# A change to a kernel

A Trainium2 kernel in Tile. Each change is traced through the code before it is run; then its result is given, and at the end why.

## The inputs

From the reference program:

~~~python
D_MODEL = 1024
BATCH = 1
SEQ = 1024
DEPTH = 2
CTX_LEN = 256
GRID_W = 64
HEAD_DIM = 64
D_MIX = D_MODEL
D_LRU = D_MIX // 2
LRU_BLOCKS = D_LRU // HEAD_DIM
LRU_BLOCK = D_LRU // LRU_BLOCKS
LRU_CONV_W = 4
LRU_PAD = (2, 1)
LRU_C = 8.0
GA_HEADS = D_MIX // 4 // HEAD_DIM
GA_KV = GA_HEADS // 2
WA_HEADS = D_MIX // 4 // HEAD_DIM
WA_KV = WA_HEADS // 2
WINDOW = 128
Q_BLOCK = 128
D_FF = 2816
FFN_CONV_W = 3
FFN_PAD = (1, 1)
ROPE_BASE = 10000.0
EPS = 1e-6
NEG_INF = -1e30
ATTN_SCALE = HEAD_DIM ** -0.5
IN_SPLITS = (D_LRU, D_LRU, GA_HEADS * HEAD_DIM, GA_KV * HEAD_DIM, GA_KV * HEAD_DIM,
             WA_HEADS * HEAD_DIM, WA_KV * HEAD_DIM, WA_KV * HEAD_DIM)
D_IN = sum(IN_SPLITS)
kernel_name = "hymba_style_rglru_gqa_swa_convffn_dit"
_drawn_inputs = setup_inputs
def setup_inputs(seed: int = 0) -> dict:
    key = jax.random.key(seed)
    ks = jax.random.split(key, 26)
    f32 = jnp.float32
    def nrm(k, shape, s):
        return jax.random.normal(k, shape, f32) * s
    u = jax.random.uniform(ks[12], (DEPTH, 2, D_LRU), f32, 0.9, 0.999)
    a0 = u ** (1.0 / LRU_C)
    lam = jnp.log(a0) - jnp.log1p(-a0)
    return {
        "x": nrm(ks[0], (BATCH, SEQ, D_MODEL), 1.0),
        "c": nrm(ks[1], (BATCH, D_MODEL), 1.0),
        "ctx": nrm(ks[2], (BATCH, CTX_LEN, D_MODEL), 1.0),
        "c_ctx": nrm(ks[3], (D_MODEL,), 1.0),
        "w_mod": nrm(ks[4], (DEPTH, D_MODEL, 6 * D_MODEL), 0.5 * D_MODEL ** -0.5),
        "b_mod": nrm(ks[5], (DEPTH, 6 * D_MODEL), 0.02),
        "norm1_g": 1.0 + nrm(ks[6], (DEPTH, D_MODEL), 0.05),
        "w_in": nrm(ks[7], (DEPTH, D_MODEL, D_IN), D_MODEL ** -0.5),
        "lru_conv_w": nrm(ks[8], (DEPTH, LRU_CONV_W, D_LRU), LRU_CONV_W ** -0.5),
        "lru_conv_b": nrm(ks[9], (DEPTH, D_LRU), 0.01),
        "lru_w_a": nrm(ks[10], (DEPTH, 2, LRU_BLOCKS, LRU_BLOCK, LRU_BLOCK), LRU_BLOCK ** -0.5),
        "lru_b_a": nrm(ks[11], (DEPTH, 2, D_LRU), 0.01),
        "lru_w_x": nrm(ks[13], (DEPTH, 2, LRU_BLOCKS, LRU_BLOCK, LRU_BLOCK), LRU_BLOCK ** -0.5),
        "lru_b_x": nrm(ks[14], (DEPTH, 2, D_LRU), 0.01),
        "lru_lam": lam,
        "ga_q_norm_g": 1.0 + nrm(ks[15], (DEPTH, HEAD_DIM), 0.05),
        "ga_k_norm_g": 1.0 + nrm(ks[16], (DEPTH, HEAD_DIM), 0.05),
        "wa_sink": nrm(ks[17], (DEPTH, WA_HEADS), 0.5),
        "w_out": nrm(ks[18], (DEPTH, D_MIX, D_MODEL), D_MIX ** -0.5),
        "norm2_g": 1.0 + nrm(ks[19], (DEPTH, D_MODEL), 0.05),
        "w_up": nrm(ks[20], (DEPTH, D_MODEL, 2 * D_FF), D_MODEL ** -0.5),
        "ffn_conv_w": nrm(ks[21], (DEPTH, FFN_CONV_W, 2 * D_FF), FFN_CONV_W ** -0.5),
        "ffn_conv_b": nrm(ks[22], (DEPTH, 2 * D_FF), 0.01),
        "w_down": nrm(ks[23], (DEPTH, D_FF, D_MODEL), D_FF ** -0.5),
        "final_norm_g": 1.0 + nrm(ks[24], (D_MODEL,), 0.05),
    }
def setup_inputs(seed=0):
    import zlib
    import numpy as np
    out = dict(_drawn_inputs(seed))
    spreads = {}
    factors = {'lru_b_a': 45.345,
     'lru_b_x': 24.375,
     'ga_q_norm_g': 8.0,
     'ga_k_norm_g': 8.0,
     'wa_sink': 64.0,
     'norm2_g': 3.007,
     'ffn_conv_b': 8.0}
    for name, (base, spread) in spreads.items():
        noise = np.random.default_rng([zlib.crc32(name.encode()), seed]).standard_normal(out[name].shape)
        drawn = base * np.exp(spread * noise) if base else spread * noise
        out[name] = jnp.asarray(drawn.astype(out[name].dtype))
    for name, factor in factors.items():
        out[name] = (out[name] * factor).astype(out[name].dtype)
    return out
~~~

## The kernel

This version passes the check below. Parts that the changes do not touch are left out, as marked.

~~~python
import math
from contextlib import ExitStack
import numpy as np
import concourse.bass as bass
import concourse.tile as tile
from concourse import mybir
F32 = mybir.dt.float32
F32R = mybir.dt.float32r
BF16 = mybir.dt.bfloat16
AF = mybir.ActivationFunctionType
OP = mybir.AluOpType
AX = mybir.AxisListType
P = 128
D = 1024
KT = D // P
SEQ = 1024
CTX = 256
TOK = SEQ + CTX
DEPTH = 2
HD = 64
DFF = 2816
NH = DFF // P
EPS = 1e-6
CHUNKS = {"c": (0, CTX), "A": (CTX, 512), "B": (CTX + 512, 512), "B0": (CTX + 512, 256), "B1": (CTX + 768, 256)}
PAD = 1288
PC, PL = 2, 260
NROW = 116
O_N1, O_N2, O_CW, O_CB, O_BA, O_BX, O_LAM, O_BM, O_FG = 0, 8, 16, 32, 36, 44, 52, 60, 108
SB0 = 16640
SB_END = 229368
class Region:
    def __init__(self, b, base, size):
        self.b, self.base, self.size, self.at = b, base, size, 0
    def take(self, name, shape, dtype=F32):
        t = self.b.sb(name, shape, dtype, self.base + self.at)
        n = int(np.prod(shape[1:])) * (2 if dtype == BF16 else 4)
        self.at += (n + 31) // 32 * 32
        assert self.at <= self.size, (name, self.at, self.size)
        return t
class Builder:
    def __init__(self, tc, io):
        self.tc, self.nc, self.io = tc, tc.nc, io
        self.n = 0
        self.ps_i = {}
    def sb(self, name, shape, dtype, off):
        self.n += 1
        return self.nc.alloc_sbuf_tensor_at(f"{name}_{self.n}", list(shape), dtype, offset=off).ap()
    def bank(self, ring):
        i = self.ps_i.get(ring, 0)
        self.ps_i[ring] = i + 1
        return self.banks[ring[i % len(ring)]]
    def act(self, out, in_, func=AF.Copy, **kw):
        return self.nc.scalar.activation(out, in_, func, **kw)
    def mm(self, out, lhsT, rhs, start, stop):
        return self.nc.tensor.matmul(out, lhsT, rhs, start=start, stop=stop)
    def tr(self, out, in_, n=P):
        return self.nc.tensor.transpose(out, in_, self.ident[:n, :n])
    def stt(self, out, in0, scalar, in1, op0, op1, eng=None):
        return (eng or self.nc.vector).scalar_tensor_tensor(out, in0, scalar, in1, op0=op0, op1=op1)
    def split(self, hi, lo, src, pool_lo=False):
        self.act(hi, src)
        if pool_lo:
            self.nc.gpsimd.tensor_tensor(lo, src, hi.bitcast(F32), op=OP.subtract)
        else:
            self.nc.vector.tensor_sub(lo, src, hi.bitcast(F32))
    def gemm(self, out, terms):
        n = len(terms) * 3
        i = 0
        for (wh, wl), (xh, xl) in terms:
            for a, b in ((wh, xh), (wh, xl), (wl, xh)):
                self.mm(out, a, b, i == 0, i == n - 1)
                i += 1
    def layout(self):
        at = SB0
        def reg(size):
            nonlocal at
            r = Region(self, at, size)
            at += size
            return r
        self.rc = reg(15840)
        self.A0 = at; at += 40 * 2048
        self.H0 = at; at += 8 * 5120
# ... lines 83 to 89 left out
    def wslot(self, off=None):
        if off is None:
            off = self.W0 + (self.w_i % 6) * 4096
            self.w_i += 1
        return self.sb("w", [P, 1024], F32R, off)
    def rawslot(self):
        t = self.sb("raw", [P, 1024], F32, self.R0 + (self.r_i % 2) * 4096)
        self.r_i += 1
        return t
    def weight(self, src, kk, n, offs=(None, None), pool_lo=True):
        raw = self.rawslot()
        self.nc.sync.dma_start(raw.rearrange("p (k n) -> p k n", k=kk), src)
        hi, lo = self.wslot(offs[0]), self.wslot(offs[1])
        self.split(hi, lo, raw, pool_lo=pool_lo)
        return hi.rearrange("p (k n) -> p k n", k=kk), lo.rearrange("p (k n) -> p k n", k=kk)
    def xtile(self, k, ch):
        if ch == "c":
            t = self.sb("ac", [P, 2, CTX], F32R, self.A0 + (32 + k) * 2048)
            return t[:, 0], t[:, 1]
        i = (0 if ch == "A" else 16) + 2 * k
        return tuple(self.sb("a", [P, 512], F32R, self.A0 + (i + j) * 2048) for j in range(2))
    def xlo(self, k, ch):
        if ch == "c":
            return self.A0 + (32 + k) * 2048 + 1024
        return self.A0 + ((0 if ch == "A" else 16) + 2 * k + 1) * 2048
    def new_x(self, chunks):
        return {ch: [self.xtile(k, ch) for k in range(KT)] for ch in chunks}
    def constants(self):
        nc, io, rc = self.nc, self.io, self.rc
        cst = self.sb("cst", [P, 516 + 128], F32, self.X0)
        nc.sync.dma_start(cst, io["cst"])
        self.ident = rc.take("ident", [P, P])
        nc.vector.tensor_copy(self.ident, cst[:, 0:128])
        self.identb = rc.take("identb", [P, P], BF16)
        nc.vector.tensor_copy(self.identb, cst[:, 0:128])
        self.masks = rc.take("masks", [P, 4, P], BF16)
        nc.vector.tensor_copy(self.masks.rearrange("p a b -> p (a b)"), cst[:, 128:640])
        self.bm = rc.take("bm", [P, 4])
        nc.vector.tensor_copy(self.bm, cst[:, 640:644])
        self.ones = rc.take("ones", [P, 1])
        nc.vector.memset(self.ones, 1.0)
        self.epsc = rc.take("epsc", [P, 1])
        nc.vector.memset(self.epsc, EPS)
        self.rope_at = rc.base + rc.at
        rc.take("rope", [P, 8, 2, HD])
        self.pcol = [rc.take("pcol", [P, NROW]) for _ in range(DEPTH)]
        self.fcol = [rc.take("fcol", [P, 4, 44]) for _ in range(DEPTH)]
        self.mod = [rc.take("mod", [P, 6, 2, KT]) for _ in range(DEPTH)]
        self.gs = [rc.take("gs", [P, 2, 2, KT]) for _ in range(DEPTH)]
        self.cond = rc.take("cond", [P, KT, 32])
        self.lcol = rc.take("lcol", [P, DEPTH, 4, 8])
        self.qkg = [rc.take("qkg", [P, 2, HD]) for _ in range(DEPTH)]
        self.sink = [rc.take("sink", [P, 4]) for _ in range(DEPTH)]
        self.small = [rc.take("small", [P, 60]) for _ in range(4)]
        self.mt = [rc.take("mt", [P, 32]) for _ in range(3)]
    def load_x(self, ch):
        nc, io = self.nc, self.io
        c0, n = CHUNKS[ch]
        src = io["ctx"][0] if ch == "c" else io["x"][0, c0 - CTX:c0 - CTX + n]
        o = self.A0 + {"A": 24, "B": 16, "c": 32}[ch] * 2048
        toks = []
        for b in range(n // P):
            t = self.sb("xt", [P, D], F32, o + b * 4096)
            nc.sync.dma_start(t, src[b * P:(b + 1) * P, :])
            toks.append(t)
        for k in range(KT):
            ps = self.bank((0, 1, 2, 3) if ch == "A" else (4, 5))
            for b, t in enumerate(toks):
                self.tr(ps[:, b * P:(b + 1) * P], t[:, k * P:(k + 1) * P])
            dst = self.h[k][:, c0:c0 + n]
            if k % 2:
                nc.vector.tensor_copy(dst, ps[:, :n])
            else:
                self.act(dst, ps[:, :n])
    def htiles(self):
        return [self.sb("h", [P, TOK], F32, self.H0 + k * 5120) for k in range(KT)]
    def load_rope(self):
        self.rope = self.sb("rope", [P, 8, 2, HD], F32, self.rope_at)
        self.nc.sync.dma_start(self.rope.rearrange("p t a d -> p t (a d)"),
                               self.io["rope"].rearrange("(t p) d -> p t d", p=P))
    def params_early(self):
        nc, io = self.nc, self.io
        craw = self.sb("craw", [16, P], F32, self.X0 + 4096)
        nc.sync.dma_start(craw[0:8], io["c"][0].rearrange("(k p) -> k p", p=P))
        nc.sync.dma_start(craw[8:16], io["c_ctx"].rearrange("(k p) -> k p", p=P))
        ps = self.bank((6,))
        self.tr(ps[:, :16], craw, 16)
        nc.vector.memset(self.cond, 0.0)
        self.act(self.cond[:, :, 0:2], ps[:, :16].rearrange("p (c k) -> p k c", c=2), AF.Silu)
    def params_load(self, l, o):
        nc, io = self.nc, self.io
        ra = self.sb("ra", [NROW, P], F32, o)
        rows = [(io["norm1_g"][l], O_N1, 8), (io["norm2_g"][l], O_N2, 8),
                (io["lru_conv_w"][l].rearrange("a b -> (a b)"), O_CW, 16),
                (io["lru_conv_b"][l], O_CB, 4),
                (io["lru_b_a"][l].rearrange("a b -> (a b)"), O_BA, 8),
                (io["lru_b_x"][l].rearrange("a b -> (a b)"), O_BX, 8),
                (io["lru_lam"][l].rearrange("a b -> (a b)"), O_LAM, 8),
                (io["b_mod"][l], O_BM, 48), (io["final_norm_g"], O_FG, 8)]
        for src, r, n in rows:
            nc.sync.dma_start(ra[r:r + n], src.rearrange("(k p) -> k p", p=P))
            yield
        rb = self.sb("rb", [88, 2, P], F32, o + 512)
        fw = io["ffn_conv_w"][l]
        nc.sync.dma_start(rb[:, 0], fw[0:2].rearrange("a (k p) -> (a k) p", p=P))
        nc.sync.dma_start(rb[0:44, 1], fw[2].rearrange("(k p) -> k p", p=P))
        nc.sync.dma_start(rb[44:88, 1], io["ffn_conv_b"][l].rearrange("(k p) -> k p", p=P))
        yield
        nc.sync.dma_start(self.qkg[l][:, 0], io["ga_q_norm_g"][l].partition_broadcast(P))
        nc.sync.dma_start(self.qkg[l][:, 1], io["ga_k_norm_g"][l].partition_broadcast(P))
        nc.sync.dma_start(self.sink[l], io["wa_sink"][l].partition_broadcast(P))
        yield
        ps = self.bank((4,))
        self.tr(ps[:, :NROW], ra, NROW)
        self.act(self.pcol[l], ps[:, :NROW])
        ps = self.bank((5,))
        for j in range(2):
            self.tr(ps[:, j * 88:(j + 1) * 88], rb[:, j], 88)
        self.act(self.fcol[l].rearrange("p a b -> p (a b)"), ps[:, :176])
        yield
    def lru_cols(self, l):
        nc = self.nc
        pc, lc = self.pcol[l], self.lcol[:, l]
        nc.vector.tensor_scalar(lc[:, 0:2].rearrange("p a b -> p (a b)"), pc[:, O_BA:O_BA + 16], 0.5, None,
                                op0=OP.mult)
        lam = pc[:, O_LAM:O_LAM + 8]
        s = self.small[3]
        e, z, z2, t, r = (s[:, 8 * i:8 * i + 8] for i in range(5))
# ... lines 218 to 220 left out
        self.act(e, e, AF.Exp)
        nc.vector.tensor_scalar(z, e, 2.0, None, op0=OP.add)
        nc.vector.reciprocal(z, z)
        nc.vector.tensor_tensor(z, z, e, op=OP.mult)
        nc.vector.tensor_tensor(z2, z, z, op=OP.mult)
        nc.vector.memset(t, 1.0 / 19.0)
        for n in range(17, 0, -2):
            nc.vector.tensor_tensor(t, t, z2, op=OP.mult)
            nc.vector.tensor_scalar(t, t, 1.0 / n, None, op0=OP.add)
        nc.vector.tensor_tensor(t, t, z, op=OP.mult)
        self.stt(t, t, 2.0, r, OP.mult, OP.add)
        nc.vector.tensor_scalar(lc[:, 2], t, 2.0, None, op0=OP.mult)
        nc.vector.tensor_scalar(lc[:, 3], t, -4.0, None, op0=OP.mult)
    def mod_step(self, l, step, raw=None):
        nc = self.nc
        j, k = divmod(step, KT)
        if raw is None:
            raw = self.rawslot()
        nc.sync.dma_start(raw, self.io["w_mod"][l][k * P:(k + 1) * P, j * D:(j + 1) * D])
        if k == 0:
            self.mod_ps = self.bank((7,))
        for g in range(4):
            self.nc.tensor.matmul(self.mod_ps[32 * g:32 * g + 32, :256], self.cond[:, k],
                                  raw[:, g * 256:(g + 1) * 256], start=(k == 0), stop=(k == KT - 1),
                                  tile_position=(0, 32 * g))
        if k < KT - 1:
            return
        s = self.sb("ms", [P, 256], F32, self.MS0)
        nc.vector.tensor_copy(s, self.mod_ps[:, :256])
        ps = self.bank((6,))
        for f in range(2):
            self.tr(ps[:, f * P:(f + 1) * P], s[:, f * P:(f + 1) * P])
        v = ps[:, :256].rearrange("p (f g c) -> p c g f", f=2, g=4)
        bm = self.pcol[l][:, O_BM + 8 * j:O_BM + 8 * j + 8].rearrange("p (g f) -> p g f", f=2)
        for c in range(2):
            nc.vector.tensor_tensor(self.mod[l][:, j, c].rearrange("p (g f) -> p g f", f=2), v[:, c], bm,
                                    op=OP.add)
        if j in (1, 4):
            w = 0 if j == 1 else 1
            g = self.pcol[l][:, (O_N1, O_N2)[w]:(O_N1, O_N2)[w] + 8]
            for c in range(2):
                self.stt(self.gs[l][:, w, c], self.mod[l][:, j, c], 1.0, g, OP.add, OP.mult)
    def mod_fill(self):
        for s in range(16, 48):
            self.mod_step(0, s, self.sb("mraw", [P, 1024], F32, self.X0 + 35872) if s < 32 else None)
            yield
    def rstd_from(self, out, v, t):
        nc = self.nc
        self.act(out, v, AF.Sqrt)
        nc.vector.reciprocal(out, out)
        nc.vector.tensor_tensor(t, out, out, op=OP.mult)
        nc.vector.tensor_tensor(t, t, v, op=OP.mult)
        nc.vector.tensor_scalar(t, t, -0.5, 1.5, op0=OP.mult, op1=OP.add)
        nc.vector.tensor_tensor(out, out, t, op=OP.mult)
    def stats_add(self, ch, k):
        nc = self.nc
        c0, n = CHUNKS[ch]
        src = self.h[k][:, c0:c0 + n]
        if k < 2:
            acc = self.sb("acc", [P, n], F32, self.T0 + 2048 * k)
            self.act(acc, src, AF.Square)
            self.acc = [acc] if k == 0 else self.acc + [acc]
        else:
            sq = self.sb("sq", [P, n], F32, self.T0 + 2048 * (2 + k % 3))
            self.act(sq, src, AF.Square)
            if k == 3:
                nc.gpsimd.tensor_tensor(self.acc[1], self.acc[1], sq, op=OP.add)
            else:
                nc.vector.tensor_add(self.acc[0], self.acc[0], sq)
            if k == 6:
                nc.vector.tensor_add(self.acc[0], self.acc[0], self.acc[1])
    def stats_fin(self, ch):
        nc = self.nc
        n = CHUNKS[ch][1]
        nb = n // P
        ps = self.bank((6,))
        for b in range(nb):
            self.mm(ps[:, b:b + 1], self.acc[0][:, b * P:(b + 1) * P], self.ones, True, True)
        s = self.small[{"A": 0, "B": 1, "c": 2, "B0": 1, "B1": 2}[ch]]
        v, y, t = s[:, 0:nb], s[:, 8:8 + nb], s[:, 16:16 + nb]
        nc.vector.tensor_scalar(v, ps[:, :nb], 1.0 / D, EPS, op0=OP.mult, op1=OP.add)
        self.rstd_from(y, v, t)
        return y
    def norm_apply(self, l, w, ch, x, y):
        nc = self.nc
        c0, n = CHUNKS[ch]
        c = 1 if ch == "c" else 0
        bc = self.bank((4, 5))
        for b in range(n // P):
            self.tr(bc[:, b * P:(b + 1) * P], y[:, b:b + 1].to_broadcast([P, P]))
        for k in range(KT):
            t = self.sb("nt", [P, n], F32, self.xlo(k, ch))
            sh = self.mod[l][:, 3 * w, c, k:k + 1]
            self.stt(t, self.h[k][:, c0:c0 + n], self.gs[l][:, w, c, k:k + 1], bc[:, :n], OP.mult, OP.mult)
            hi, lo = x[k]
            if k in (2, 5):
                self.act(t, t, AF.Identity, bias=sh)
                self.act(hi, t)
                nc.gpsimd.tensor_tensor(lo, t, hi.bitcast(F32), op=OP.subtract)
                continue
            self.act(hi, t, AF.Identity, bias=sh)
            self.stt(lo, t, sh, hi.bitcast(F32), OP.add, OP.subtract)
    def stats(self, ch):
        for k in range(KT):
            self.stats_add(ch, k)
        return self.stats_fin(ch)
    def norm(self, l, w, ch, x):
        self.norm_apply(l, w, ch, x, self.stats(ch))
    def load_bd(self, l):
        nc = self.nc
        bd = self.sb("bd", [P, 2, 2, 4, P], F32, self.H0 + 6 * 5120)
        nc.gpsimd.memset(bd, 0.0)
        for a, name in ((0, "lru_w_a"), (1, "lru_w_x")):
            for o in range(2):
                for d in range(2):
                    src = self.io[name][l, d].rearrange("(t o) c e -> o c t e", o=2)[o]
                    nc.sync.dma_start(bd[64 * o:64 * o + 64, a, d, :, 64 * o:64 * o + 64], src)
        self.bd = bd
    def proj(self, l, i, ch, x, w, ring):
        n = CHUNKS[ch][1]
        ps = self.bank(ring)
        self.gemm(ps[:, :n], [((w[0][:, k], w[1][:, k]), x[ch][k]) for k in range(KT)])
        return i, ch, ps[:, :n]
    def lru_evac(self, l, i, ch, ps):
        ct, gate = divmod(i, 2)
        c0, n = CHUNKS[ch]
        if not gate:
            r = self.lru_raw(ct)
            p0 = PC if ch == "c" else PL + c0 - CTX
            self.act(r[:, p0:p0 + n], ps)
        else:
            self.act(self.lru_gate(ct)[:, c0:c0 + n], ps, AF.Gelu_apprx_tanh)
    def lslot(self, i, w=TOK):
        return self.sb("lru", [P, w], F32, self.X0 + i * 5120 + (32 if i else 0))
    def lru_raw(self, ct):
        if ct not in self.raws:
            r = self.raws[ct] = self.lslot(0, PAD)
            for a, b in ((0, 2), (258, 260), (1284, 1286)):
                self.nc.gpsimd.memset(r[:, a:b], 0.0)
        return self.raws[ct]
    def lru_gate(self, ct):
        if ct not in self.gates:
            self.gates[ct] = self.lslot(2)
        return self.gates[ct]
    def lru_conv(self, l, ct):
        pc = self.pcol[l]
        r = self.raws[ct]
        u = self.lslot(1)
        cw = lambda i: pc[:, O_CW + 4 * i + ct:O_CW + 4 * i + ct + 1]
        for p0, c0, n in ((PC, 0, CTX), (PL, CTX, SEQ)):
            self.act(u[:, c0:c0 + n], r[:, p0:p0 + n], AF.Identity, bias=pc[:, O_CB + ct:O_CB + ct + 1],
                     scale=cw(2))
            for i, s in ((0, -2), (1, -1), (3, 1)):
                self.stt(u[:, c0:c0 + n], r[:, p0 + s:p0 + s + n], cw(i), u[:, c0:c0 + n], OP.mult, OP.add)
        return u
    def lru(self, l, ct, u):
# ... lines 377 to 379 left out
        for d in range(2):
            j = 4 * d + ct
            A, B, C = (self.lslot(3 + (self.lru_i + q) % 4) for q in range(3))
            self.lru_i += 3
            for dst, a in ((A, 0), (B, 1)):
                for ch in ("c", "A", "B"):
                    c0, n = CHUNKS[ch]
                    ps = self.bank((4, 5))
                    self.mm(ps[:, :n], self.bd[:, a, d, ct], u[:, c0:c0 + n], True, True)
                    self.act(dst[:, c0:c0 + n], ps[:, :n], AF.Tanh, scale=0.5, bias=lc[:, a, j:j + 1])
            self.act(C, A, AF.Tanh, scale=lc[:, 2, j:j + 1], bias=lc[:, 2, j:j + 1])
            self.act(A, A, AF.Exp, scale=lc[:, 3, j:j + 1], bias=lc[:, 3, j:j + 1])
            self.stt(C, A, 1.0, C, OP.add, OP.mult)
            nc.vector.tensor_scalar(A, C, -1.0, 1.0, op0=OP.mult, op1=OP.add)
            self.stt(C, A, 1.0, C, OP.add, OP.mult)
            self.act(C, C, AF.Sqrt, scale=0.25)
            self.stt(B, B, 1.0, u, OP.add, OP.mult)
            nc.vector.tensor_tensor(B, B, C, op=OP.mult)
            scan = nc.vector.tensor_tensor_scan
            if d == 0:
                scan(C, A, B, 0.0, OP.mult, OP.add)
            else:
                scan(C[:, :CTX][:, ::-1], A[:, :CTX][:, ::-1], B[:, :CTX][:, ::-1], 0.0, OP.mult, OP.add)
                scan(C[:, CTX:][:, ::-1], A[:, CTX:][:, ::-1], B[:, CTX:][:, ::-1], C[:, 0:1], OP.mult, OP.add)
            hs.append(C)
        self.hs = hs
    def lru_out(self, l, ct):
        nc = self.nc
        c0 = 0 if l < DEPTH - 1 else CTX
        hs = self.hs
        y = self.sb("ya", [P, TOK], F32, self.H0 + ct * 5120)
        nc.vector.tensor_add(y[:, c0:], hs[0][:, c0:], hs[1][:, c0:])
        nc.vector.tensor_mul(y[:, c0:], y[:, c0:], self.gates[ct][:, c0:])
        self.ya[ct] = y
    def lru_weight(self, l, i, pool_lo=True):
        win = self.io["w_in"][l].rearrange("(k p) n -> p k n", p=P)
        c = (i % 2) * 512 + (i // 2) * P
        return self.weight(win[:, :, c:c + P], 8, P, pool_lo=pool_lo)
    def first_weights(self, l):
        return {i: self.lru_weight(l, i, i > 0) for i in range(3)}
    def in_proj(self, l, x, wc, fillers):
        nc, io = self.nc, self.io
        need = l < DEPTH - 1
        win = io["w_in"][l].rearrange("(k p) n -> p k n", p=P)
        self.raws, self.gates, self.ya, self.lru_i = {}, {}, {}, 0
        def save(ks):
            c0 = 0 if need else CTX
            for k in ks:
                nc.sync.dma_start(self.hsp[k][:, c0:], self.h[k][:, c0:])
        save((6, 7))
        self.load_bd(l)
        wp = {}
        def load(grp):
            ex = {1: (self.X0, self.X0 + 35872), 3: (self.X0 + 10240, self.X0 + 14336)}
            wp[grp] = [self.weight(win[:, 4 * q:4 * q + 4, 1024 + 256 * grp:1280 + 256 * grp], 4, 256,
                                   ex[grp] if q and grp in ex else (None, None), pool_lo=grp != 1)
                       for q in range(2)]
        done = set()
        for ct in range(4):
            for i in (2 * ct, 2 * ct + 1):
                if i not in wc:
                    wc[i] = self.lru_weight(l, i)
                if i == 7:
                    load(0)
                for ch in ("A", "B", "c"):
                    if ch == "c" and i % 2 and not need:
                        continue
                    for i2 in ((0, 1, 2) if (i, ch) == (0, "A") else (i,)):
                        if (i2, ch) not in done:
                            done.add((i2, ch))
                            ps = self.proj(l, i2, ch, x, wc[i2], (i2,) if (i, ch) == (0, "A") else (3, 0, 1, 2))
                            if (ct, i2) == (0, 2):
# ... lines 452 to 454 left out
                    if ch != "B":
                        next(fillers, None)
                if i % 2 == 0:
                    u = self.lru_conv(l, ct)
# ... lines 459 to 507 left out
        need = l < DEPTH - 1
# ... lines 509 to 529 left out
    def global_qk(self, l):
        self.RT, self.RN = self.X0 + 30208, 2
        self.rms_heads(l)
        qs = [(self.gq[t // 5][:, t % 5:t % 5 + n], t, n) for t, n in ((2, 2), (4, 1), (5, 2), (7, 2), (9, 1))]
        self.apply_rope([(self.gk[:, 2:6], 2, 4), (self.gk[:, 6:10], 6, 4)], 2)
        self.apply_rope(qs, 4)
# ... lines 536 to 549 left out
    def kv_prep(self, g, K, V, idx):
# ... lines 551 to 553 left out
        KA, KB = (self.sb("K", [P, TOK], F32R, ko + 5120 * j) for j in range(2))
# ... lines 555 to 573 left out
    def tt2(self, dtype=F32R):
        self.t2_i += 1
        return self.sb("t2", [P, 512], dtype, self.TT + 2048 * (self.t2_i % 2))
    def prologue(self, l, kind, g, q, ctxq, unit):
        nc = self.nc
        KA = unit["kv"][0]
# ... lines 580 to 583 left out
        QA, QB = (self.sb("Q", [P, 4, P], F32R, qo + 2048 * j) for j in range(2))
        Q = self.gq if kind == "g" else self.wq
# ... lines 586 to 592 left out
        ps = self.bank((6, 7))
# ... lines 594 to 602 left out
        mt = self.mt[i]
# ... lines 604 to 641 left out
        ps = self.bank((6, 7))
# ... lines 643 to 647 left out
    def main(self, l, kind, g, q, ctxq, unit, mix, tick):
        nc = self.nc
        KA, KB, Vt = unit["kv"]
        QA, QB = unit["Q"]
# ... lines 652 to 663 left out
        O = self.bank((4, 5))
# ... lines 665 to 702 left out
    def finish(self, kind, g, q, ctxq, O, late, mix):
# ... lines 704 to 708 left out
        R = self.sb("R", [P, 256], F32, self.RY)
# ... lines 710 to 722 left out
    def attention_begin(self, l):
        need = l < DEPTH - 1
# ... lines 725 to 745 left out
        while self.ready < 1:
            next(self.preps)
    def prep_all(self, l):
        for un in self.units:
            kind, g, q, c = un
            idx = 2 * (kind == "w") + g
            if len(self.kvs) <= idx:
                K, V = (self.gk, self.gv) if kind == "g" else (self.wk, self.wv)
                yield from self.kv_prep(g, K, V, idx)
            unit = {"kv": self.kvs[idx]}
            self.state.append(unit)
            yield from self.prologue(l, kind, g, q, c, unit)
            self.ready += 1
            yield
    def attention(self, l, mix):
        units = self.units
        self.RT, self.RN = self.A0 + 30 * 2048, 2
        side = iter(())
        steps = 9
        def tick(left):
            i = self.cur
            next(side, None)
            if self.ready >= min(i + 3, len(units)):
                return
            need = (i + 2 - self.ready) * steps - self.done
            if i + 2 < len(units) and units[i + 1][:2] != units[i][:2]:
                need += 4
            for _ in range(max(2, -(-need // (left + 1)))):
                if self.ready >= min(i + 3, len(units)):
                    return
                r = self.ready
                with self.tc.high_priority(200):
                    next(self.preps, None)
                self.done = 0 if self.ready > r else self.done + 1
        self.done = 0
        for i, un in enumerate(units):
            self.cur = i
            while self.ready <= i:
                next(self.preps)
                self.done = 0
            self.main(l, *un, self.state[i], mix, tick)
            if i < 4:
                self.mix_lru(l, i, mix)
            if i == 4:
                side = self.load_window(l)
            if i == len(units) // 2 - 3:
                for _ in side:
                    pass
        for _ in self.pend:
            pass
    def mix_lru(self, l, ct, mix):
        for ch in mix:
            c0, n = CHUNKS[ch]
            hi, lo = mix[ch][ct]
            self.split(hi, lo, self.ya[ct][:, c0:c0 + n])
    def load_window(self, l):
        nc = self.nc
        need = l < DEPTH - 1
        hs = lambda i, shape: self.sb("wq", shape, F32, self.H0 + i * 5120)
        self.wq = [hs(0, [P, 5, 256]), hs(1, [P, 5, 256])]
        self.wk, self.wv = hs(2, [P, 10, P]), hs(3, [P, 10, P])
        q0 = 0 if need else 2
        nc.sync.dma_start(self.wk, self.wsp[1, :, :, 0:P].rearrange("t p n -> p t n"))
        nc.sync.dma_start(self.wv, self.wsp[1, :, :, P:].rearrange("t p n -> p t n"))
        nc.sync.dma_start(self.wq[0][:, q0:], self.wsp[0, q0:5].rearrange("t p n -> p t n"))
        nc.sync.dma_start(self.wq[1], self.wsp[0, 5:].rearrange("t p n -> p t n"))
        yield
        for w in ((self.wk[:, 2:6], 2, 4), (self.wk[:, 6:10], 6, 4)):
            self.apply_rope([w], 2)
            yield
        for t, n in ((2, 2), (4, 1), (5, 2), (7, 2), (9, 1)):
            self.apply_rope([(self.wq[t // 5][:, t % 5:t % 5 + n], t, n)], 4)
            yield
    def out_proj(self, l, mix, chunks):
        nc, io = self.nc, self.io
        wout = io["w_out"][l].rearrange("(k p) n -> p k n", p=P)
        c0 = 0 if "c" in chunks else CTX
        self.h = self.htiles()
        for k in range(KT):
            nc.sync.dma_start(self.h[k][:, c0:], self.hsp[k][:, c0:])
        def one(n, ch, w):
            c0, m = CHUNKS[ch]
            ps = self.bank((0, 1, 2, 3))[:, :m]
            self.gemm(ps, [((w[0][:, k], w[1][:, k]), mix[ch][k]) for k in range(KT)])
            hv = self.h[n][:, c0:c0 + m]
            self.stt(hv, ps, self.mod[l][:, 2, 1 if ch == "c" else 0, n:n + 1], hv, OP.mult, OP.add)
        for n in range(5):
            w = self.weight(wout[:, :, n * P:(n + 1) * P], 8, P, pool_lo=n > 1)
            for ch in chunks:
                one(n, ch, w)
        ws = [self.weight(wout[:, :, n * P:(n + 1) * P], 8, P,
                          tuple(self.X0 + 4096 * (2 * (n - 5) + j) for j in range(2))) for n in range(5, 8)]
        x = self.new_x(chunks)
        for ch in chunks:
            for n in range(5, 8):
                one(n, ch, ws[n - 5])
            self.norm(l, 1, ch, x[ch])
        return x
    def ffn(self, l, x, chunks, fillers):
        nc, io = self.nc, self.io
        cs = "c" in chunks
        wup = io["w_up"][l].rearrange("(k p) n -> p k n", p=P)
        wdn = io["w_down"][l]
        fc = self.fcol[l]
        X = self.X0
        raws = [self.sb("fr", [P, PAD], F32, X + (4 + j) * 5152) for j in range(2)]
        for r in raws:
            for a, b in ((0, 2), (258, 260), (1284, 1286)):
                nc.gpsimd.memset(r[:, a:b], 0.0)
        a0 = PC if cs else PL
        a1 = PL + SEQ
        order = ("A", "B", "c") if cs else ("A", "B")
        ys, cv = {}, {}
        def fetch(j, z):
            if z < 2:
                t = z * NH + j
                return self.weight(wup[:, :, t * P:(t + 1) * P], 8, P)
            raw = self.rawslot()
            nc.sync.dma_start(raw, wdn[j * P:(j + 1) * P, :])
            hi, lo = self.wslot(), self.wslot()
            self.split(hi, lo, raw, pool_lo=True)
            return hi, lo
        stages = [(j, z) for j in range(NH) for z in (0, 1)]
        for j in range(NH - 3):
            stages.insert(3 * j + 4, (j, 2))
        stages += [(j, 2) for j in range(NH - 3, NH)]
        got = {}
        def weights(j, z):
            i = stages.index((j, z))
            for s in stages[i:i + 2]:
                if s not in got:
                    got[s] = fetch(*s)
            return got[j, z]
        def up(j, z):
            wh, wl = weights(j, z)
            for ch in order:
                c0, n = CHUNKS[ch]
                ps = self.bank((0, 1, 2, 3))[:, :n]
                self.gemm(ps, [((wh[:, k], wl[:, k]), x[ch][k]) for k in range(KT)])
                p0 = PC if ch == "c" else PL + c0 - CTX
                self.act(raws[z][:, p0:p0 + n], ps)
        def conv(j, z):
            t = z * NH + j
            c = self.sb("cv", [P, PAD], F32, X + (6 + z) * 5152)
            r = raws[z]
            self.act(c[:, a0:a1], r[:, a0:a1], AF.Identity, scale=fc[:, 1, t:t + 1], bias=fc[:, 3, t:t + 1])
            self.stt(c[:, a0:a1], r[:, a0 - 1:a1 - 1], fc[:, 0, t:t + 1], c[:, a0:a1], OP.mult, OP.add)
            self.stt(c[:, a0:a1], r[:, a0 + 1:a1 + 1], fc[:, 2, t:t + 1], c[:, a0:a1], OP.mult, OP.add)
            cv[j, z] = c[:, a0:a1]
            if z == 0:
                self.act(cv[j, 0], cv[j, 0], AF.Silu)
                return
            g = cv[j, 0]
            nc.vector.tensor_mul(g, g, cv[j, 1])
            yo = X + 2 * (j % 2) * 5152 if j < NH - 1 else self.A0 + 32 * 2048
            yh, yl = (self.sb("y", [P, PAD], F32R, yo + q * 5152) for q in range(2))
            self.split(yh[:, a0:a1], yl[:, a0:a1], g)
            ys[j] = (yh, yl)
        def add(ps, n, ch):
            c0, m = CHUNKS[ch]
            hv = self.h[n][:, c0:c0 + m]
            self.stt(hv, ps, self.mod[l][:, 5, 1 if ch == "c" else 0, n:n + 1], hv, OP.mult, OP.add)
        def term(j, n, ch):
            c0, m = CHUNKS[ch]
            p0 = PC if ch == "c" else PL + c0 - CTX
            hi, lo = got[j, 2]
            yh, yl = ys[j]
            return (hi[:, n * P:(n + 1) * P], lo[:, n * P:(n + 1) * P]), (yh[:, p0:p0 + m], yl[:, p0:p0 + m])
        def down(js, parts, ring, after=None):
            for j in js:
                weights(j, 2)
            for ch in parts:
                for n in range(KT):
                    ps = self.bank(ring[ch] if after else ring)[:, :CHUNKS[ch][1]]
                    self.gemm(ps, [term(j, n, ch) for j in js])
                    add(ps, n, ch)
                if after is not None:
                    after(ch)
        for j in range(NH):
            up(j, 0)
            next(fillers, None)
            conv(j, 0)
            up(j, 1)
            next(fillers, None)
            if j == NH - 2:
                next(fillers, None)
            if j == NH - 1:
                conv(j, 1)
            if 0 < j < NH - 2:
                down((j - 1,), order, (4, 5, 6))
            if j < NH - 1:
                conv(j, 1)
        down((NH - 3,), order, (0, 1, 2, 3, 4, 5))
        ring = {ch: (3, 7) if ch == "c" else (0, 1, 2, 3, 7) for ch in CHUNKS}
        return lambda after: down((NH - 2, NH - 1), order if cs else ("A", "B0", "B1"), ring, after)
    def final(self, ch):
        nc = self.nc
        c0, n = CHUNKS[ch]
        t0 = c0 // P - 2
        fg = self.pcol[0]
        hg = []
        for k in range(KT):
            self.stats_add(ch, k)
            t = self.sb("hg", [P, 512], F32, self.A0 + 2048 * (k + (0 if ch == "A" else 8)) + (1024 if ch == "B1" else 0))
            t = t[:, :n]
            self.act(t, self.h[k][:, c0:c0 + n], AF.Copy, scale=fg[:, O_FG + k:O_FG + k + 1])
            hg.append(t)
        out = [self.sb("ot", [P, D], F32, self.A0 + 2048 * (16 + 2 * (t0 + b))) for b in range(n // P)]
        for half in range(2):
            for b in range(n // P):
                ps = self.bank((4, 5, 7))
                for q in range(4):
                    self.tr(ps[:, q * P:(q + 1) * P], hg[4 * half + q][:, b * P:(b + 1) * P])
                self.act(out[b][:, half * 512:half * 512 + 512], ps)
        y = self.stats_fin(ch)
        for b in range(n // P):
            o = out[b]
            nc.vector.tensor_scalar(o, o, y[:, b:b + 1], None, op0=OP.mult)
            r0 = c0 - CTX + b * P
            nc.sync.dma_start(self.io["out"][0, r0:r0 + P, :], o)
    def build(self, ctx):
        tc, nc, io = self.tc, self.nc, self.io
        pp = ctx.enter_context(tc.tile_pool(name="ps", bufs=1, space=bass.MemoryType.PSUM))
        self.banks = [pp.tile([P, 512], F32, name=f"bank{i}", tag=f"bank{i}") for i in range(8)]
        self.hsp = nc.dram_tensor("h_spill", [KT, P, TOK], F32).ap()
        self.wsp = nc.dram_tensor("w_spill", [2, 10, P, 256], F32).ap()
        self.layout()
        self.constants()
        self.mr = [self.rc.take("mr", [P, 4, 2], F32R) for _ in range(3)]
        self.MS0 = self.rc.base + self.rc.at
        self.rc.at += 2048
        assert self.rc.at <= self.rc.size, self.rc.at
        self.T0 = self.X0 + 30944
        self.params_early()
        self.h = self.htiles()
        self.load_x("A")
        for k in range(KT):
            self.stats_add("A", k)
        loads = self.params_load(0, self.X0 + 4608)
        for s in range(16):
            next(loads, None)
            next(loads, None)
            if s == 7:
                for _ in loads:
                    pass
            self.mod_step(0, s, self.sb("mraw", [P, 1024], F32, self.X0 + 8704 + 4096 * (s % 5)))
            if s == 8:
                y = self.stats_fin("A")
            if s == 7:
                self.lru_cols(0)
        first = self.first_weights(0)
        x = self.new_x(("A", "B", "c"))
        self.norm_apply(0, 0, "A", x["A"], y)
        self.load_x("B")
        self.norm(0, 0, "B", x["B"])
        self.load_x("c")
        self.norm(0, 0, "c", x["c"])
        self.load_rope()
        for l in range(DEPTH):
            need = l < DEPTH - 1
            chunks = ("A", "B", "c") if need else ("A", "B")
            if l:
                first = self.first_weights(l)
            self.in_proj(l, x, first, self.mod_fill() if l == 0 else iter(()))
            mix = self.new_x(chunks)
            self.attention(l, mix)
            rope = self.sb("mraw", [P, 1024], F32, self.rope_at)
            x = self.out_proj(l, mix, chunks)
            fill = (self.mod_step(l + 1, s, rope) for s in range(48)) if need else iter(())
            last = self.ffn(l, x, chunks, fill)
            for _ in fill:
                pass
            if need:
                x = self.new_x(("A", "B", "c"))
                last(lambda ch: self.norm(l + 1, 0, ch, x[ch]))
                self.load_rope()
            else:
                last(lambda ch: self.final(ch))
def host_constants():
    cst = np.zeros((P, 644), np.float32)
    cst[:, :128] = np.eye(P, dtype=np.float32)
    r, c = np.meshgrid(np.arange(P), np.arange(P), indexing="ij")
    neg = np.float32(-1e30)
    cst[:, 128:256] = np.where(c > r, neg, np.float32(0))
    cst[:, 256:512] = neg
    cst[:, 512:640] = np.where(c < r, neg, np.float32(0))
    for i in range(4):
        cst[2 * i:2 * i + 2, 640 + i] = 1
    inv = np.float32(10000.0) ** (-np.arange(16, dtype=np.float32) / np.float32(16))
    t = np.arange(SEQ)
    row, col = (t // 64).astype(np.float32), (t % 64).astype(np.float32)
    ang = np.concatenate([row[:, None] * inv, col[:, None] * inv], -1).astype(np.float32)
    co, si = np.cos(ang), np.sin(ang)
    rope = np.concatenate([co, co, -si, si], -1).astype(np.float32)
    return {"cst": cst, "rope": rope}
_INS = ["x", "c", "ctx", "c_ctx", "w_mod", "b_mod", "norm1_g", "w_in", "lru_conv_w", "lru_conv_b", "lru_w_a",
        "lru_b_a", "lru_w_x", "lru_b_x", "lru_lam", "ga_q_norm_g", "ga_k_norm_g", "wa_sink", "w_out", "norm2_g",
        "w_up", "ffn_conv_w", "ffn_conv_b", "w_down", "final_norm_g"]
def kernel(**inputs):
    import concourse.bacc as bacc
    from concourse.bass_utils import run_bass_kernel_spmd
    nc = bacc.Bacc("TRN2", target_bir_lowering=False, num_devices=1)
    arrays, io = {}, {}
    for name, a in [(n, inputs[n]) for n in _INS] + list(host_constants().items()):
        a = np.ascontiguousarray(a)
        arrays[f"in_{name}"] = a
        io[name] = nc.dram_tensor(f"in_{name}", a.shape, mybir.dt.from_np(a.dtype), kind="ExternalInput").ap()
    io["out"] = nc.dram_tensor("out_0", (1, SEQ, D), F32, kind="ExternalOutput").ap()
# ... lines 1054 to 1058 left out
~~~

## The check

Each version is built for the chip and then run in the instruction-level simulator with its race detector on. The run must end, and the outputs must be finite and agree with the reference within bounds. A version can fail by a data race, a semaphore race, a deadlock, NaN or inf, wrong values, a read of memory that it has not written, or a refusal by the build. The simulator fills memory that was never written with NaN and refuses most reads of bytes that still belong to an earlier tile. Tile gives a tile its slot at its first write; tiles of one tag take their slots in the order in which the code first writes them, while other ready work may be reordered; a deadlock over slots is found when the kernel is built.

## Change 1, to the kernel above

~~~diff
--- before.py
+++ after.py
@@ -128,6 +128,8 @@
         nc.vector.tensor_copy(self.bm, cst[:, 640:644])
         self.ones = rc.take("ones", [P, 1])
         nc.vector.memset(self.ones, 1.0)
+        self.ones32 = rc.take("ones32", [P, 32])
+        nc.vector.memset(self.ones32, 1.0)
         self.epsc = rc.take("epsc", [P, 1])
         nc.vector.memset(self.epsc, EPS)
         self.rope_at = rc.base + rc.at
@@ -260,6 +262,54 @@
             g = self.pcol[l][:, (O_N1, O_N2)[w]:(O_N1, O_N2)[w] + 8]
             for c in range(2):
                 self.stt(self.gs[l][:, w, c], self.mod[l][:, j, c], 1.0, g, OP.add, OP.mult)
+    def mod_rows(self, l):
+        nc = self.nc
+        pc, eng = self.pcol[l], nc.gpsimd
+        todo = []
+        for j in range(6):
+            cs = range(2 if j < 2 or l < DEPTH - 1 else 1)
+            w = 512 // len(cs)
+            todo += [(j, cs, w, c0, k) for c0 in range(0, D, w) for k in range(KT)]
+        def load(i):
+            j, cs, w, c0, k = todo[i]
+            raw = self.sb("mraw", [P, w], F32, self.MS0)
+            nc.sync.dma_start(raw, self.io["w_mod"][l][k * P:(k + 1) * P, j * D + c0:j * D + c0 + w])
+            return raw
+        raw = load(0)
+        for i, (j, cs, w, c0, k) in enumerate(todo):
+            yield
+            acc = [self.sb("macc", [P, w], F32, self.rope_at + 1024 * c) for c in cs]
+            for c in cs:
+                t = self.sb("mt", [P, w], F32, self.rope_at + 2048) if k else acc[c]
+                eng.tensor_scalar(t, raw, self.cond[:, k, c:c + 1], None, op0=OP.mult)
+                if k:
+                    eng.tensor_tensor(acc[c], acc[c], t, op=OP.add)
+            if i + 1 < len(todo):
+                raw = load(i + 1)
+            if k < KT - 1:
+                continue
+            yield
+            ng = w // P
+            ps = self.bank((7,))
+            for c in cs:
+                for g in range(4):
+                    o = (g % ng) * P
+                    nc.tensor.matmul(ps[32 * g:32 * g + 32, c * P:(c + 1) * P], self.ones32,
+                                     acc[c][:, o:o + P], start=True, stop=True, tile_position=(0, 32 * g))
+            s = self.sb("ms", [P, 256], F32, self.rope_at)[:, :P * len(cs)]
+            nc.vector.tensor_copy(s, ps[:, :P * len(cs)])
+            yield
+            ps = self.bank((7,))
+            n0 = c0 // P
+            for c in cs:
+                self.tr(ps[:, c * P:(c + 1) * P], s[:, c * P:(c + 1) * P])
+            for c in cs:
+                v = ps[:, c * P:(c + 1) * P].rearrange("p (g r) -> p r g", g=4)[:, 0, :ng]
+                m = self.mod[l][:, j, c, n0:n0 + ng]
+                nc.vector.tensor_tensor(m, v, pc[:, O_BM + 8 * j + n0:O_BM + 8 * j + n0 + ng], op=OP.add)
+                if j in (1, 4):
+                    q = (O_N1 if j == 1 else O_N2) + n0
+                    self.stt(self.gs[l][:, j // 4, c, n0:n0 + ng], m, 1.0, pc[:, q:q + ng], OP.add, OP.mult)
     def mod_fill(self):
         for s in range(16, 48):
             self.mod_step(0, s, self.sb("mraw", [P, 1024], F32, self.X0 + 35872) if s < 32 else None)
@@ -283,7 +333,7 @@
         else:
             sq = self.sb("sq", [P, n], F32, self.T0 + 2048 * (2 + k % 3))
             self.act(sq, src, AF.Square)
-            if k == 3:
+            if k in (3, 5):
                 nc.gpsimd.tensor_tensor(self.acc[1], self.acc[1], sq, op=OP.add)
             else:
                 nc.vector.tensor_add(self.acc[0], self.acc[0], sq)
@@ -919,16 +969,14 @@
                     ps = self.bank(ring[ch] if after else ring)[:, :CHUNKS[ch][1]]
                     self.gemm(ps, [term(j, n, ch) for j in js])
                     add(ps, n, ch)
+                    if n in (1, 3, 5, 7):
+                        next(fillers, None)
                 if after is not None:
                     after(ch)
         for j in range(NH):
             up(j, 0)
-            next(fillers, None)
             conv(j, 0)
             up(j, 1)
-            next(fillers, None)
-            if j == NH - 2:
-                next(fillers, None)
             if j == NH - 1:
                 conv(j, 1)
             if 0 < j < NH - 2:
@@ -1009,9 +1057,8 @@
             self.in_proj(l, x, first, self.mod_fill() if l == 0 else iter(()))
             mix = self.new_x(chunks)
             self.attention(l, mix)
-            rope = self.sb("mraw", [P, 1024], F32, self.rope_at)
             x = self.out_proj(l, mix, chunks)
-            fill = (self.mod_step(l + 1, s, rope) for s in range(48)) if need else iter(())
+            fill = self.mod_rows(l + 1) if need else iter(())
             last = self.ffn(l, x, chunks, fill)
             for _ in fill:
                 pass
~~~

### Trace

1. Hunks in order.
- `constants`: adds `ones32` [P,32] fp32 to region `rc` (128 B), memset by VectorE.
- `mod_rows`: new generator. `mraw` at `MS0`; `macc`, `mt`, `ms` at `rope_at`; bank 7; writes `mod[l]` and `gs[l]`.
- `stats_add`: k=5 moves to GpSimd and `acc[1]`.
- `down`: `next(fillers)` at n = 1, 3, 5, 7; the filler calls in the `j` loop of `ffn` go.
- `build`: `fill` becomes `mod_rows(l + 1)`; the `rope` staging tensor goes.

2. Does `rc` still fit in 15840 B? Bytes, each rounded up to 32:
- ident 512, identb 256, masks 1024, bm 32, ones 32, ones32 128, epsc 32: 2016.
- rope 4096: 6112. pcol 2×480: 7072. fcol 2×704: 8480. mod 2×384: 9248. gs 2×128: 9504.
- cond 1024: 10528. lcol 256: 10784. qkg 2×512: 11808. sink 2×32: 11872.
- small 4×256: 12896. mt 3×128: 13280. mr 3×32: 13376. `MS0` +2048: 15424.
15424 ≤ 15840, so `assert self.rc.at <= self.rc.size` holds with 416 B spare.

3. `stats_add`. `acc[0]` takes k = 0, 2, 4, 6, `acc[1]` takes 1, 3, 5; at k=6 `acc[0] += acc[1]`, after k=5; k=7 then adds to `acc[0]`. All eight squares count once. The `sq` slots (k%3) are unchanged, and the GpSimd operands are in SBUF.

4. Length of `todo` for l=1, the only call (`need` is true for layer 0 only). j=0,1: `cs` has two entries, w=256, four `c0`, 32 items each. j=2..5: one entry, w=512, two `c0`, 16 items each. Total 128 items; 16 groups end at k=7 with two more yields: 160 yields. Are c=1 values for j≥2 needed in layer 1? `chunks` is ("A","B") there, and `final` reads no `mod`. `norm(l + 1, 0, "c", ...)` reads `mod[:, 0, 1]` and `gs[:, 0, 1]`, both from j=0,1, which keep both c. `in_proj` and methods that `attention` runs, such as `main`, have lines left out; the printed ones read no `mod`.

5. How many `next` calls arrive? `down((j - 1,), order, (4, 5, 6))` runs for j=1..19: 19×3 chunks×4 = 228 calls, more than 160. The generator ends at call 161, in the 14th `down` (j=14). All of `mod[1]` and `gs[1]` is traced before `last(...)` calls `norm`, and the calls inside `last` hit an exhausted generator. Bank 7 is in the ring only of that last `down`; during j=1..14 `up` uses banks 0–3 and `down` 4–6, so no accumulation group is open on bank 7.

6. Byte layout in the 4096 B rope area.
- w=256: `acc[0]` at 0–1024, `acc[1]` at 1024–2048, `mt` at 2048–3072, `raw` 1024 B at `MS0`.
- w=512: `acc[0]` at 0–2048, `mt` at 2048–4096, `raw` 2048 B, exactly the reservation.
- `ms` covers 0–1024, over `acc[0]`. It is written by `tensor_copy(s, ps[...])`, which reads the bank that the matmuls reading `acc` wrote, so the readers finish first.
The old code used `rope_at` as staging through `ffn` as well, and `self.load_rope()` after `last` rewrites it under a new name before layer 1 reads it.

7. Who writes `macc` under the name that reads it? `acc = [self.sb("macc", ...) for c in cs]` stands inside the item loop, so it runs for every k. `sb` increments `self.n` and calls `alloc_sbuf_tensor_at(f"{name}_{self.n}", ...)`: each call gives a new tensor on the same bytes.
- i=0 (j=0, c0=0, k=0): `t = ... if k else acc[c]`, so `tensor_scalar` writes `macc_a` (c=0) and `macc_b` (c=1). No read.
- i=1 (k=1): new tensors `macc_c`, `macc_d`. `tensor_scalar` writes a new `mt`, then `eng.tensor_tensor(acc[c], acc[c], t, op=OP.add)` reads `macc_c`. Nothing has written `macc_c`; bytes 0–1024 of the area were last written as `macc_a`.
- i=7 (k=7) and every later k>0 item repeat this.
Does the passing code keep a handle where it accumulates? `stats_add` stores `self.acc = [acc] if k == 0 else self.acc + [acc]` and reuses it; `lru_raw` caches in `self.raws`; `mod_step` keeps `self.mod_ps`. The places that make a new name over old bytes (`nt` over `xlo`, `htiles` in `out_proj`, `ms`) write it before reading. `mod_rows` at k=1 does not. The simulator refuses most reads of bytes that still belong to an earlier tile, and this read occurs on every schedule. Call 1 stops at the first `yield`, call 2 runs i=0, call 3 runs i=1: n=5 of chunk "A" in `down((0,), ...)` of layer 0.

8. Is there a refusal at build that would come earlier?
- GpSimd `tensor_scalar` reads `raw` and the pointer scalar `cond[:, k, c:c + 1]`, all fp32 SBUF from partition 0. The Trainium skill, "PSUM — Partial Sum Buffer", bars GpSimd from PSUM, and neither GpSimd line has a PSUM operand.
- The matmul has `ones32` [128,32] stationary, output at partitions 32g with `tile_position=(0, 32 * g)`, 128 columns, within one bank. The same page allows different column tiles on one bank.
- c=1's `start=True` clears bits over c=0's columns, but c=0's groups are closed and the data stays.
- The VectorE add has one PSUM input `v` and one SBUF input.
No operand here breaks a stated rule.

9. Values, supposing the bytes were read as intended. `acc[p, n]` = Σ_k w[kP+p, n]·cond[p,k,c]; the ones-matmul sums over p. Quadrant g holds column block `g % ng`. After the transpose, column 32g of partition p is block g, element p; `[:, 0, :ng]` picks those into `mod[:, j, c, n0:n0 + ng]`, n0 = c0/128. For j=0, c0=256: ng=2, n0=2, bias rows `O_BM + 2, 3`. `j // 4` gives 0 for j=1 and 1 for j=4. The indexing agrees with `mod_step`.

10. Ordering. `load(i + 1)` makes a new `mraw` on `MS0` while item i's GpSimd reads of the old one may be pending; the old `ms` tensors rotated on `MS0` by the same kind of allocation. For `macc`, the k=1 instruction also writes the bytes, so overlap tracking by address would order it after k=0; if tracking were by name only, a race report on these bytes is possible. Consecutive GpSimd instructions here touch each core's own partitions.

11. Weighing. Space, filler count, bank use, operand legality and indexing close. The first fault is step 7: `eng.tensor_tensor(acc[c], acc[c], t, op=OP.add)` at k=1 reads a freshly named `macc` whose bytes belong to the k=0 tensor, independent of schedule. A race on the same bytes is only possible and ranks below. The forecast is a refused read of another tile's data, early in layer 0's `ffn`.

Verdict before the run: it reads memory that it has not written, or goes out of bounds (chance of passing: 14 in 100).

### Result

The version read memory that it had not written, or went out of bounds.

~~~text
RuntimeError: Attempt to read data for sbuf tensor macc_1063_7176 (id: 1068) accessed memory that's potentially conflicting with
  - macc_1060_7162 (line 47, 
~~~

## Trying a fix

Step 7 found this fault. `sb` numbers fit it: `macc_1060` is item 0's c=0 sum; `macc_1061`, `mraw_1062` follow; `macc_1063` is item 1's unwritten c=0 name. The message is cut after "line 47,". The sums must be named once per group, at k=0.

~~~diff
--- before.py
+++ after.py
@@ -279,5 +279,6 @@
         for i, (j, cs, w, c0, k) in enumerate(todo):
             yield
-            acc = [self.sb("macc", [P, w], F32, self.rope_at + 1024 * c) for c in cs]
+            if k == 0:
+                acc = [self.sb("macc", [P, w], F32, self.rope_at + 1024 * c) for c in cs]
             for c in cs:
                 t = self.sb("mt", [P, w], F32, self.rope_at + 2048) if k else acc[c]
~~~

`todo` has k innermost, so every group starts at k=0 and its seven additions now read the tensors that k=0 wrote. `ms` overwrites them only after the ones-matmuls have read them. Offsets, the 15424 B total and 160 yields stay as they were. The remaining risk is a fault in the fold, the transpose or the reuse of `MS0`, which the early refusal could have hidden; their arithmetic checks out, so a pass is likely. Chance of passing: 88 in 100.

The patched version passed the check.

The passing run confirms that one handle per group removes the refusal and that the check finds no second fault in `mod_rows` behind it; the patched version was not run on a chip. The same instructions read and write the same addresses as before, so the patch gives the bytes one owner and quiets the check rather than altering the arithmetic. It gives up nothing of the change. The `stats_add` and `down` hunks were not tested alone.

## Why change 1 failed

The deciding rule comes from the check: most reads of bytes that still belong to an earlier tile are refused, even where the address is the intended one. Before the change, `mod_step` summed over k in PSUM under the one handle `self.mod_ps`, so no SBUF tensor was renamed in mid-sum.

Both names have the same address, so the bytes hold the intended partial sum, and likely only the checker objects, provided Tile orders the two names by address; not run on a chip.

The trace in hindsight. Step 7 decided it, by the real cause. The recount confirms 15424 B, 128 items, 160 yields, 228 calls and the end at j=14.

Step 4 rested on left-out lines of `in_proj` and of methods that `attention` runs, such as `main`; the patched version, which leaves out the same c=1 values, bears it out in the simulator only. Steps 8 and 9 are borne out there too, since its GpSimd lines, matmuls and indexing stand unchanged and passed. Step 10's possible race was not reported; the patched version keeps one `macc` handle per group, so that pair of names is gone, while `mraw` is still renamed over old bytes at `MS0`, written by its DMA before it is read, and passed.

To carry over. When a change accumulates in a loop into a tensor placed at a fixed SBUF offset, check that the allocating call runs only on the trip that first writes it and that later trips read that same handle. Run the second trip by hand and name the writer of each input.
